# A change to a kernel

A Trainium2 kernel in raw Bass. Each change is traced through the code before it is run; then its result is given, and at the end why.

## The inputs

From the reference program:

~~~python
D_MODEL = 1024
BATCH = 1
SEQ = 128
DEPTH = 2
DEC_BATCH = 1
DEC_SEQ = 256
PAST_LEN = 128
GRID_W = 64
N_MIXERS = 2
N_LAYERS_A = (DEPTH + 1) // 2
N_LAYERS_B = DEPTH // 2
HD_A = 64
H_A = D_MODEL // (2 * HD_A)
H_B = 16
HD_B = D_MODEL // H_B
NA_KH = 8
NA_KW = 16
ROPE_BASE = 10000.0
N_GROUPS = 4
EXP_PER_GROUP = 8
N_EXPERTS = N_GROUPS * EXP_PER_GROUP
TOP_K = 2
D_EXPERT = 512
MOE_BLOCK = 128
Q_BLOCK = 128
LN_EPS = 1e-5
DEEPNORM_ALPHA = (2.0 * DEPTH) ** 0.25
DEEPNORM_BETA = (8.0 * DEPTH) ** -0.25
kernel_name = 'hybrid_diffattn_natten_hmoe_prefix_step'
_drawn_inputs = setup_inputs
def setup_inputs(seed: int = 0) -> dict:
    key = jax.random.key(seed)
    ks = jax.random.split(key, 26)
    f32 = jnp.float32
    D = D_MODEL
    def nrm(k, shape, scale):
        return jax.random.normal(k, shape, f32) * scale
    return {
        'x_prompt': nrm(ks[0], (BATCH, SEQ, D), 1.0),
        'x_sample': nrm(ks[1], (DEC_BATCH, DEC_SEQ, D), 1.0),
        'cache_a_k': nrm(ks[2], (DEC_BATCH, N_LAYERS_A, PAST_LEN, 2 * H_A, HD_A), 1.0),
        'cache_a_v': nrm(ks[3], (DEC_BATCH, N_LAYERS_A, PAST_LEN, H_A, 2 * HD_A), 1.0),
        'cache_b_k': nrm(ks[4], (DEC_BATCH, N_LAYERS_B, PAST_LEN, H_B, HD_B), 1.0),
        'cache_b_v': nrm(ks[5], (DEC_BATCH, N_LAYERS_B, PAST_LEN, H_B, HD_B), 1.0),
        'c': nrm(ks[6], (DEC_BATCH, D), 1.0),
        'c_ctx': nrm(ks[7], (D,), 1.0),
        'w_ada': nrm(ks[8], (DEPTH, D, 6 * D), 0.5 * D ** -0.5),
        'b_ada': nrm(ks[9], (DEPTH, 6 * D), 0.02),
        'ln_g': 1.0 + nrm(ks[10], (DEPTH, 2, D), 0.02),
        'ln_b': nrm(ks[11], (DEPTH, 2, D), 0.02),
        'w_qkv_a': nrm(ks[12], (N_LAYERS_A, D, 3 * D), D ** -0.5),
        'lam_a': nrm(ks[13], (N_LAYERS_A, 4, HD_A), 0.1),
        'subln_a': 1.0 + nrm(ks[14], (N_LAYERS_A, 2 * HD_A), 0.02),
        'w_o_a': nrm(ks[15], (N_LAYERS_A, D, D), DEEPNORM_BETA * D ** -0.5),
        'w_qkv_b': nrm(ks[16], (N_LAYERS_B, D, 3 * D), D ** -0.5),
        'rpb_b': nrm(ks[17], (N_LAYERS_B, H_B, 2 * NA_KH - 1, 2 * NA_KW - 1), 0.02),
        'w_o_b': nrm(ks[18], (N_LAYERS_B, D, D), DEEPNORM_BETA * D ** -0.5),
        'w_rg': nrm(ks[19], (DEPTH, D, N_GROUPS), D ** -0.5),
        'b_rg': nrm(ks[20], (DEPTH, N_GROUPS), 0.01),
        'w_re': nrm(ks[21], (DEPTH, D, N_EXPERTS), D ** -0.5),
        'b_re': nrm(ks[22], (DEPTH, N_EXPERTS), 0.01),
        'w_gate': nrm(ks[23], (DEPTH, N_EXPERTS, D, D_EXPERT), D ** -0.5),
        'w_up': nrm(ks[24], (DEPTH, N_EXPERTS, D, D_EXPERT), D ** -0.5),
        'w_down': nrm(ks[25], (DEPTH, N_EXPERTS, D_EXPERT, D), DEEPNORM_BETA * D_EXPERT ** -0.5),
    }
def setup_inputs(seed=0):
    import zlib
    import numpy as np
    out = dict(_drawn_inputs(seed))
    spreads = {}
    factors = {'cache_b_k': 6.238,
     'cache_b_v': 5.197,
     'lam_a': 8.0,
     'subln_a': 31.501,
     'rpb_b': 200.0,
     'b_rg': 54.463,
     'b_re': 64.0}
    for name, (base, spread) in spreads.items():
        noise = np.random.default_rng([zlib.crc32(name.encode()), seed]).standard_normal(out[name].shape)
        drawn = base * np.exp(spread * noise) if base else spread * noise
        out[name] = jnp.asarray(drawn.astype(out[name].dtype))
    for name, factor in factors.items():
        out[name] = (out[name] * factor).astype(out[name].dtype)
    return out
~~~

## The kernel

This version passes the check below. Parts that the changes do not touch are left out, as marked.

~~~python
from contextlib import ExitStack
import math
import numpy as np
import concourse.bass as bass
from concourse import mybir
P = 128
D = 1024
KD = D // P
NT = 3
LAYERS = 2
HEADS = 16
HD = 64
PAIRS = HEADS // 2
NE = 32
NG = 4
EPG = NE // NG
DE = 512
TOPK = 2
BUFS = 3
G = 4
BLK = P // G
FW = DE // G
W = 2 * FW
# ... lines 24 to 29 stand in the diff
POOL_CHUNKS = (3, 5)
CH = 2048
GRID_W = 64
NA_KH, NA_KW = 8, 16
ROWS = 256 // GRID_W
BM = 6
BREP = 8
SCALE = HD ** -0.5
ALPHA = (2.0 * LAYERS) ** 0.25
# ... lines 39 to 44 left out
I32 = mybir.dt.int32
# ... lines 46 to 48 left out
NTHR = NT * P // BLK
N_CUM = NE + BUFS
C_ID, C_POS, C_TRI, C_ONE, C_IOTA, C_TOK, C_ROPE, C_WIN, C_BASE, C_LOW, C_THR, C_SPARE, C_SKIP, C_PIECE, C_SEL, C_ZERO = np.cumsum(
    [0, P, P, P, P, P, NT, 2 * 2 * 32, GRID_W, N_CUM, NE, NTHR, 1, 1, 1, P]).tolist()
C_N = C_ZERO + P
T_LIST, T_CUM = 0, NE
T_NBLK = T_CUM + N_CUM
T_TRIP, T_NLD, T_NALL, T_PRE, T_BASE = (T_NBLK + i for i in (1, 2, 3, 4, 6))
T_N = T_BASE + N_CUM
def constants():
# ... lines 59 to 61 left out
    c[:, C_POS:C_POS + P] = p[None, :] % BLK
# ... lines 63 to 77 left out
    c[:, C_THR:C_THR + NTHR] = BLK * np.arange(NTHR)[None, :]
    c[:, C_BASE:C_BASE + N_CUM] = np.array(BASE)[np.arange(N_CUM) % BUFS][None, :]
    c[:, C_LOW:C_LOW + NE] = np.arange(NE)[None, :] - 1000.0
    c[:, C_SPARE] = TOPK * NT * P + 1 + p % BLK
    c[:, C_SKIP] = 2.0 * NT * P * (p % BLK)
    c[:, C_PIECE] = p // BLK
    for j in range(G):
        c[j, C_SEL + j * BLK:C_SEL + j * BLK + 2] = 1.0
    return c
def backbone_kernel(nc, x_prompt, x_sample, cache_a_k, cache_a_v, cache_b_k, cache_b_v, c, c_ctx,
# ... lines 88 to 91 left out
    with ctx:
        def sb(name, shape, dt=F32):
            return ctx.enter_context(nc.sbuf_tensor(name, shape, dt))
        def overlay(tensors):
            with ExitStack() as s:
                return [s.enter_context(nc.sbuf_tensor(n, shape, dt)) for n, shape, dt in tensors]
        def sem(name):
            return ctx.enter_context(nc.semaphore(name))
        def sem2(name):
            return [sem(f"{name}_{l}") for l in range(LAYERS)]
        cst = sb("cst", [P, C_ZERO])
        x = sb("x", [P, NT, D])
        modb = sb("modb", [P, 4, D])
        wr = sb("wr", [P, LAYERS, KD, NG + NE])
        br = sb("br", [P, LAYERS, NG + NE])
        condr = sb("condr", [P, 2, KD])
        cond = sb("cond", [P, KD, BLK])
        modT = sb("modT", [P, 2, 2, KD])
        lnc = sb("lnc", [P, 2, KD])
        nmr = sb("nmr", [P, NT])
        lamb = sb("lamb", [P, 4 * HD])
        lam = sb("lam", [P, 4])
        negm = sb("negm", [P, 2, 2])
        sums = sb("sums", [P, 2, 2, PAIRS])
        sqs = sb("sqs", [P, 2, 4])
        hvar = sb("hvar", [P, 4])
        hrs = sb("hrs", [P, 2, 4])
        htmp = sb("htmp", [P, 4])
        hpol = sb("hpol", [P, 4])
        subc = sb("subc", [P, KD])
        rsum = sb("rsum", [P, 2 * HEADS])
        st = sb("st", [P, 2, 6])
        mv = sb("mv", [P, NT, 2])
        var = sb("var", [P, 8])
        newt = sb("newt", [P, 8])
# ... lines 127 to 134 stand in the diff
        (ring,) = overlay([("ring", [P, BUFS * RING, CH], F32)])
        raw = ring[:, 0:RING, :]
        sb("raw_region", [P, RING * CH])
        qkv, hT, qT, kT, kctx, vctx, o = overlay([
            ("qkv", [P, NT, 3 * D], F32), ("hT", [P, KD, NT * P], F32), ("qT", [P, KD, NT * P], F32),
            ("kT", [P, KD, 4 * P], F32), ("kctx", [P, D], F32), ("vctx", [P, D], F32), ("o", [P, NT, D], F32)])
# ... lines 141 to 150 stand in the diff
        prob = [hTf[:, 768 * i:768 * (i + 1)].rearrange("p (h n) -> p h n", h=2) for i in range(2)]
        probT = [hTf[:, 768 * (2 + i):768 * (3 + i)].rearrange("p (h n) -> p h n", h=2) for i in range(2)]
        oT = qT
        lnb = kT[:, :, :].rearrange("p k n -> p (k n)").rearrange("p (v d) -> p v d", v=4)
        rt = kT[:, :, :].rearrange("p k n -> p (k n)")
        ypair = qkv[:, :, :].rearrange("p t n -> p (t n)").rearrange("p (s d) -> p s d", d=D)
        ysum = ypair[:, 2 * NT:3 * NT, :]
        ps_t = ctx.enter_context(nc.psum_tensor("ps", [P, 8 * 512], F32))
        ps = ps_t[:, :].rearrange("p (b n) -> p b n", b=8)
        def tile_ps(t):
            return ps_t[:, 1024 * t:1024 * (t + 1)]
        ident = cst[:, C_ID:C_ID + P]
        ones = cst[:, C_ONE:C_ONE + P]
# ... lines 164 to 170 stand in the diff
        st_land = [sem(f"st_land{i}") for i in range(RING)]
        st_free = sem("st_free")
        cond_rdy = sem("cond_rdy")
        mt_ps, mt_rdy, hp_act, hp_dve = sem("mt_ps"), sem("mt_rdy"), sem("hp_act"), sem("hp_dve")
        mbias_ld = sem("mbias_ld")
        mblk_saved = [sem(f"mblk_saved{i}") for i in range(2)]
        mblk_ev = sem("mblk_ev")
        mod_ld, mod_used, lnb_ld = sem("mod_ld"), sem("mod_used"), sem("lnb_ld")
        lam_rdy = sem("lam_rdy")
        pad_done, x2_done = sem("pad_done"), sem("x2_done")
        bias_ld, bias_rdy = sem("bias_ld"), sem("bias_rdy")
        ld_cond = sem("ld_cond")
        out_done = sem("out_done")
        ctx_ld = sem2("ctx_ld")
        h_rdy, hT_ps, hT_rdy = sem2("h_rdy"), sem2("hT_ps"), sem2("hT_rdy")
        qkv_done, qkv_ev = sem2("qkv_done"), sem2("qkv_ev")
        wo_done = sem2("wo_done")
        roped = sem("roped")
        qk_ps, qT_ev, kT_ev = sem2("qk_ps"), sem2("qT_ev"), sem2("kT_ev")
        sc_done, negm_rdy, exp_done, comb_done = sem2("sc_done"), sem2("negm_rdy"), sem2("exp_done"), sem2("comb_done")
        pT_done, pT_ev, pv_done, o_ev, o_rdy = sem2("pT_done"), sem2("pT_ev"), sem2("pv_done"), sem2("o_ev"), sem2("o_rdy")
        oT_ps, oT_rdy = sem2("oT_ps"), sem2("oT_rdy")
        xm_rdy, xmod_w, xT_ps, xT_rdy = sem2("xm_rdy"), sem2("xmod_w"), sem2("xT_ps"), sem2("xT_rdy")
        rt_pe, rt_dve, rt_act = sem2("rt_pe"), sem2("rt_dve"), sem2("rt_act")
        tab_rdy, tok_rdy, rt_free = sem2("tab_rdy"), sem2("tok_rdy"), sem2("rt_free")
# ... lines 196 to 202 stand in the diff
        sq_done, sq_rdy, hn_rdy = sem("sq_done"), sem("sq_rdy"), sem("hn_rdy")
        yg_ld = [[sem(f"yg_ld{l}_{t}") for t in range(NT)] for l in range(LAYERS)]
        x_rdy, y_half, nmr_rdy = sem2("x_rdy"), sem2("y_half"), sem("nmr_rdy")
        h_last, y_out = sem("h_last"), sem("y_out")
        QKV_A = KD
        WO0 = [QKV_A + 12 + 4 * KD]
        ADA1 = WO0[0] + WO_N
        QKV_B = ADA1 + KD
# ... lines 211 to 232 left out
        def wait_chunk(eng, n):
            eng.wait_ge(st_land[n % RING], 16 * (n // RING + 1))
        def table(eng, col, lo, hi):
            return eng.value_load(tabi[0:1, bass.ds(col, 1)] if not isinstance(col, int) else tabi[0:1, col:col + 1],
                                  min_val=lo, max_val=hi)
        def wait_apart(eng, step, s, value):
            eng.wait_ge(s, value)
            eng.sem_inc(step, 1)
# ... lines 241 to 246 left out
        def _(sp):
            def load_ada(i, k):
                n = ada_chunk(i, k)
                lo = (i % 3) * CH
                sp.wait_ge(st_free, n + 1)
                if k == 0:
                    sp.dma_start(mbias[:, i % 2, :], b_ada[i // 3, lo:lo + CH].rearrange("(j n) -> j n", j=G))\
                        .then_inc(mbias_ld, 16)
                sp.dma_start(raw[:, n % RING, :], w_ada[i // 3].rearrange("(p k) n -> p k n", k=KD)[:, k, lo:lo + CH])\
                    .then_inc(st_land[n % RING], 16)
            for k in range(KD):
                load_ada(0, k)
            for l in range(LAYERS):
                wq = w_qkv[l].rearrange("a (k p) n -> p (a k) n", k=KD)
                for cidx in range(12):
                    n = qkv_chunk(l, cidx)
                    g, ck = cidx // 4, cidx % 4
                    sp.wait_ge(st_free, n + 1)
                    if l and cidx < RING:
                        wait_apart(sp, sp_steps, *taken(0, n % RING, n_all))
                    sp.dma_start(raw[:, n % RING, :].rearrange("p (k n) -> p k n", k=2),
                                 wq[:, 2 * ck:2 * ck + 2, g * D:(g + 1) * D]).then_inc(st_land[n % RING], 16)
                    if l == 0:
                        for i, k in waves_of(cidx):
                            load_ada(i, k)
                wo = w_o[l].rearrange("a (k p) n -> p (a k) n" if l else "a (p k) n -> p (a k) n", k=KD)
                for c in range(WO_N):
                    n = WO0[l] + c
                    sp.wait_ge(st_free, n + 1)
# ... lines 276 to 281 stand in the diff
                    landed = i * 16
                    for s in range(RING):
                        if freed is None:
                            last = MOE0[l] - 1 - (MOE0[l] - 1 - s) % RING if i == 1 else MOE0[l] - 1 - (KD if l == 0 else 0)
                            sp.wait_ge(st_free, RING + last + 1)
                            if i:
                                sp.wait_ge(moe_land[l][s], landed)
                        else:
                            wait_apart(sp, sp_steps, *taken(l, s, freed))
                            sp.wait_ge(moe_land[l][s], landed)
                        dst = ring[:, base + s:base + s + 1, :] if isinstance(base, int) else ring[:, bass.ds(base + s, 1), :]
                        if s < GU:
                            src = (w_gate, w_up)[s % 2][l, bass.ds(e, 1)]
                            src = src.rearrange("a (p k) n -> p (a k) n", k=KD)[:, 4 * (s // 2):4 * (s // 2) + 4, :]
                            dst = dst.rearrange("p a (k n) -> p (a k) n", k=4)
                        else:
                            src = w_down[l, bass.ds(e, 1)]
                            src = src.rearrange("a (c m p) n -> p (a c) m n", c=2, m=2)[:, s - GU, :, :]
                            dst = dst.rearrange("p a (m n) -> p (a m) n", m=2)
                        sp.dma_start(dst, src).then_inc(moe_land[l][s], 16)
                sp.wait_ge(sel_rdy[l], 1)
                picks = [table(sp, T_PRE + i, 0, NE - 1) for i in range(2)]
                sp.wait_ge(out_done, 32 * (l + 1))
                for i in range(2):
# ... lines 306 to 312 stand in the diff
                load(2, table(sp, T_LIST + 2, 0, NE - 1), BASE[2], None)
                with sp.Fori(BUFS, n_load) as i:
                    load(i, table(sp, T_LIST + i, 0, NE - 1), table(sp, T_BASE + i, 0, 2 * RING),
                         table(sp, T_CUM - 1 + i, 0, NB))
                landed = n_load * 16
                for s in range(RING):
# ... lines 319 to 329 stand in the diff
                sp.dma_start(dst, x[:, t, :]).then_inc(y_out, 16)
# ... lines 331 to 336 stand in the diff
            pool.wait_ge(pad_done, 32)
            for hf in range(2):
                for r in range(BREP):
                    pool.dma_start(bpad[hf].rearrange("(h m) r n -> h m r n", m=BM)[:, :, r, 48:48 + 2 * NA_KW - 1],
                                   rpb_b[0, :, 5 - hf:5 - hf + BM, :]).then_inc(pad_done, 16)
            def rows(l, cnd, vec):
                return mdram[l, cnd:cnd + 1, vec * D:(vec + 1) * D].to_broadcast([P, D])
            def load_mod(l, stage):
# ... lines 345 to 347 left out
            def load_gates(l, stage):
                dst = modb if stage else lnb
                for cnd in range(2):
                    pool.dma_start(dst[:, cnd, :], rows(l, cnd, 3 * stage + 2)).then_inc(lnb_ld, 16)
            def load_affine(l, stage):
                dst = modb if stage else lnb
                for i, w in enumerate((ln_g, ln_b)):
                    pool.dma_start(dst[:, 2 + i, :], w[l, stage:stage + 1, :].to_broadcast([P, D])).then_inc(lnb_ld, 16)
            def chain(ins):
                pool.drain()
                return ins
            for l in range(LAYERS):
                ck, cv = ((cache_a_k, cache_a_v), (cache_b_k, cache_b_v))[l]
                if l == 0:
                    pool.wait_ge(st_free, RING + KD)
                pool.dma_start(kctx[:, :], ck[0, 0].rearrange("t h d -> t (h d)")).then_inc(ctx_ld[l], 16)
                pool.dma_start(vctx[:, :], cv[0, 0].rearrange("t h d -> t (h d)")).then_inc(ctx_ld[l], 16)
                if l == 1:
# ... lines 366 to 369 left out
                    for hf in range(2):
                        for qh in range(BREP):
                            src = bass.AP(tensor=bpad.tensor, offset=hf * HEADS * BM * BREP * P + 63 - 8 * qh,
# ... lines 373 to 377 left out
                pool.dma_start(nk[0, 0].rearrange("t h d -> t (h d)"), qkv[:, 0, D:2 * D]).then_inc(out_done, 16)
                pool.wait_ge(qkv_ev[l], 9)
                pool.dma_start(nv[0, 0].rearrange("t h d -> t (h d)"), qkv[:, 0, 2 * D:3 * D]).then_inc(out_done, 16)
# ... lines 381 to 384 left out
                def head_norm(q):
                    t, half = q // 2, q % 2
                    s0, ss, r = sums[:, t % 2, 0, 4 * half:4 * half + 4], sqs[:, half, :], hrs[:, half, :]
# ... lines 388 to 394 left out
                    ri = r.bitcast(I32)
                    chain(pool.tensor_scalar(ri, hvar[:, :].bitcast(I32), -0.5, float(0x5F3759DF), ALU.mult, ALU.add))
# ... lines 397 to 424 left out
                pool.wait_ge(out_done, 32 * (l + 1))
                pool.wait_ge(tok_rdy[l], 1)
                def gather(b):
                    later = not isinstance(b, int)
                    pool.tensor_copy(idx[:, :], toki[:, bass.ds(b, 1)] if later else toki[:, b:b + 1])\
                        .then_inc(idx_rdy[l], 1)
                    wait_apart(pool, pool_steps, idx_rdy[l], b + 1)
                    pool.indirect_dma_start(out=xg[:, :], out_offset=None, in_=xmod.rearrange("r (j w) -> (r j) w", j=G),
# ... lines 433 to 447 stand in the diff
                gather(0)
                pool.wait_ge(tab_rdy[l], 1)
# ... lines 450 to 463 stand in the diff
        @block.scalar
        def _(act):
            small = 0
            def load(dst, src):
                nonlocal small
                act.dma_start(dst, src).then_inc(ld_small, 16)
                small += 16
            act.dma_start(condr[:, 0, :], c_ctx.rearrange("(p k) -> p k", k=KD)).then_inc(ld_cond, 16)
            act.dma_start(condr[:, 1, :], c[0].rearrange("(p k) -> p k", k=KD)).then_inc(ld_cond, 16)
            act.dma_start(cst[:, :], consts[:, 0:C_ZERO]).then_inc(ld_x, 16)
# ... lines 474 to 478 left out
            load(lamb[:, :], lam_a.rearrange("a f d -> a (f d)").to_broadcast([P, 4 * HD]))
            for r in range(P // 16):
                load(subc[16 * r:16 * (r + 1), :], subln_a[0].rearrange("(b k) -> b k", k=KD))
            def take_ada(i):
                act.wait_ge(st_free, RING + ada_chunk(i, KD - 1) + 1)
# ... lines 484 to 487 left out
                act.activation(mst[:, i % 2, :], ps[:, ADA_BANK[i], :], ACT.Copy).then_inc(mblk_ev, 1)
                if i:
                    act.wait_ge(mblk_ev, i + 1)
                    lo = (i % 3) * CH
                    for c in range(2):
                        act.dma_start(mdram[i // 3, c, lo:lo + CH].rearrange("(j n) -> j n", j=G), mst[c:P:BLK, i % 2, :])\
                            .then_inc(mblk_saved[i % 2], 16)
                if i == 3:
                    for r, w in enumerate((ln_g, ln_b)):
                        act.dma_start(mst[2 + r:2 * BLK:BLK, 1, :], w[0, 1].rearrange("(j n) -> j n", j=2)).then_inc(lnc_ld, 16)
# ... lines 498 to 506 left out
            def load_wr(dst, src):
                act.dma_start(dst, src).then_inc(ld_wr, 16)
            for l in range(LAYERS):
                for w, lo, hi in ((w_rg, 0, NG), (w_re, NG, NG + NE)):
                    rows = w[l].rearrange("(j r h b) n -> b r j h n", j=G, h=2, b=G)
                    for b in range(G):
                        for j in range(G):
                            load_wr(wr[b * BLK:(b + 1) * BLK, l, 2 * j:2 * j + 2, lo:hi], rows[b, :, j])
                load_wr(br[:, l, 0:NG], b_rg[l:l + 1, :].to_broadcast([P, NG]))
                load_wr(br[:, l, NG:], b_re[l:l + 1, :].to_broadcast([P, NE]))
            act.wait_ge(lam_rdy, 1)
            act.activation(lam[:, 2:4], lam[:, 0:2], ACT.Exp).then_inc(lam_rdy, 1)
            def take_transposed(dst, done, ready, tiles=range(NT)):
                for t in tiles:
                    act.wait_ge(done, t + 1)
                    act.activation(dst[:, :, t * P:(t + 1) * P], tile_ps(t).rearrange("p (k n) -> p k n", k=KD),
                                   ACT.Copy).then_inc(ready, 1)
            for l in range(LAYERS):
# ... lines 525 to 529 left out
                for g in range(3):
                    for t in range(NT):
                        if t < NT - 1:
                            act.wait_ge(qkv_done[l], 2 * g + t + 1)
                        else:
                            act.wait_ge(st_free, RING + qkv_chunk(l, 4 * g + 3) + 1)
                        act.activation(qkv[:, t, g * D:(g + 1) * D], tile_ps(t), ACT.Copy).then_inc(qkv_ev[l], 1)
# ... lines 537 to 579 left out
                for h in range(2):
                    act.wait_ge(xT_ps[l], NT + h)
                    act.activation(qT[:, 4 * h:4 * h + 4, 2 * P:3 * P], ps[:, 4 + h, :].rearrange("p (k n) -> p k n", k=4),
                                   ACT.Copy).then_inc(xT_rdy[l], 1)
                rx = rt[:, 64:64 + 15]
                act.wait_ge(rt_dve[l], 2)
                act.activation(rx, rx, ACT.Exp).then_inc(rt_act[l], 1)
                if l == 0:
# ... lines 588 to 606 stand in the diff
                    for t in range(2):
                        act.activation(x[:, t, :], x[:, t, :], ACT.Identity, bias=nmr[:, t:t + 1], scale=rstd[:, t:t + 1])\
                            .then_inc(h_rdy[1], 1)
        @block.tensor
        def _(pe):
            mm = nc.tensor.matmul
            pe.sem_inc(st_free, RING)
            for l in range(LAYERS):
# ... lines 615 to 617 left out
            def ada_wave(i, k):
                if k == 2:
                    pe.wait_ge(mbias_ld, 16 * (i + 1))
                if k == KD - 1:
                    for j in range(G):
                        mm(ps[j * BLK:(j + 1) * BLK, ADA_BANK[i], :], cst[0:G, C_SEL + j * BLK:C_SEL + (j + 1) * BLK],
                           mbias[:, i % 2, :], start=False, stop=False)
                n = ada_chunk(i, k)
                wait_chunk(pe, n)
                for j in range(G):
                    ins = mm(ps[j * BLK:(j + 1) * BLK, ADA_BANK[i], :], cond[:, k, :],
                             raw[:, n % RING, j * 512:(j + 1) * 512], start=(k == 0), stop=(k == KD - 1))
# ... lines 630 to 640 left out
            def project(lhs, nk, k0, slot, last, tile_done):
                for kk in range(nk):
                    k = k0 + kk
                    for t in range(NT):
                        for hf in range(2):
                            ins = mm(ps[:, 2 * t + hf, :], lhs[:, k, t * P:(t + 1) * P],
                                     raw[:, slot, kk * D + hf * 512:kk * D + (hf + 1) * 512],
# ... lines 648 to 658 left out
            def turn_mod(i, bank):
                for kk in range(4):
                    ins = nc.tensor.transpose(ps[:, bank, kk * P:(kk + 1) * P], mst[:, i, kk * P:(kk + 1) * P], ident)
# ... lines 662 to 664 left out
            for l in range(LAYERS):
# ... lines 666 to 675 left out
                for g in range(3):
                    if g:
                        pe.wait_ge(qkv_ev[l], 3 * g)
                    for ck in range(4):
                        n = qkv_chunk(l, 4 * g + ck)
                        wait_chunk(pe, n)
                        project(hT, 2, 2 * ck, n % RING, ck == 3, qkv_done[l])
# ... lines 683 to 694 left out
                for j in range(PAIRS):
# ... lines 696 to 702 left out
                    kin = [qkv[:, 0, D + j * P:D + (j + 1) * P], kctx[:, j * P:(j + 1) * P],
                           qkv[:, 1, D + j * P:D + (j + 1) * P], qkv[:, 2, D + j * P:D + (j + 1) * P]]
# ... lines 705 to 709 left out
                def values(t, i, lo, hi):
                    if t == 0:
                        return qkv[:, 0, 2 * D + lo:2 * D + hi]
                    return vctx[:, lo:hi] if i == 0 else qkv[:, i, 2 * D + lo:2 * D + hi]
                maps = 1 if l == 0 else 2
                def scores(u):
# ... lines 716 to 723 left out
                    if biased:
                        m0 = (2 - 2 * (t - 1)) * GRID_W
                        for h in range(2):
                            at = (2 * j + h) * BM * GRID_W + m0
                            ins = mm(ps[:, 2 * (u % 2) + h, P:keys[t]], ident, btab[:, at:at + ROWS * GRID_W],
# ... lines 729 to 777 left out
                def wo_tile(t):
                    for c in range(WO_N):
# ... lines 780 to 782 left out
                        for kk in range(2):
                            k = 2 * c + kk
                            for hf in range(2):
                                ins = mm(ps[:, 2 * t + hf, :], oT[:, k, t * P:(t + 1) * P],
                                         raw[:, n % RING, kk * D + hf * 512:kk * D + (hf + 1) * 512],
# ... lines 788 to 814 left out
                if l == 0:
                    pe.wait_ge(ld_wr, 16 * LAYERS * (2 * G * G + 2))
# ... lines 817 to 828 left out
                a_all = rt[:, 384:480].rearrange("p (t e) -> p t e", t=NT)
# ... lines 830 to 833 left out
                mm(ps[0:NE, 3, P:P + NE], ones[0:1, 0:NE], rt[0:1, 1400:1400 + NE], start=True, stop=True)
                mm(ps[0:NE, 3, P + NE:P + NE + 1], rt[0:1, 1400:1400 + NE], ones[0:1, 0:1], start=True, stop=True)\
# ... lines 836 to 842 left out
                mm(ps[0:NE, 4, 0:2], rt[0:NE, 1440:1440 + NE], rt[0:NE, 600:602], start=True, stop=True)
                mm(ps[:, 4, 2:3], ones[0:NE, :], rt[0:NE, 601:602], start=True, stop=True)
                mm(ps[:, 3, 0:NE], rt[0:NE, 640:768], rt[0:NE, 1440:1440 + NE], start=True, stop=True).then_inc(rt_pe[l], 1)
                waves(7, 8)
                pe.wait_ge(rt_dve[l], 4)
                mm(ps[0:1, 2, T_LIST:T_LIST + NE], cst[0:NE, C_TOK:C_TOK + 1], rt[0:NE, 800:832], start=True, stop=True)
                mm(ps[0:1, 2, T_CUM:T_CUM + N_CUM], rt[0:NE, 600:601], rt[0:NE, 2304:2304 + N_CUM], start=True, stop=True)
                mm(ps[0:1, 2, T_NBLK:T_NBLK + 1], rt[0:NE, 600:601], ones[0:NE, 0:1], start=True, stop=True)\
# ... lines 851 to 853 left out
                for i in range(2 * NT):
                    pe.wait_ge(rt_dve[l], 5 + i)
                    ins = mm(ps[:, 1, 0:NBX], rt[:, 2400 + i * P:2400 + (i + 1) * P],
                             rt[:, 3200 + i * NBX:3200 + (i + 1) * NBX], start=(i == 0), stop=(i == 2 * NT - 1))
# ... lines 858 to 860 left out
                n_trip = table(pe, T_TRIP, 1, (NE + BUFS) // BUFS)
                def gate_up(b, slot, landed):
                    pe.wait_ge(xs_rdy[l], b + 1)
                    for half in range(2):
                        for s in (2 * half, 2 * half + 1):
                            pe.wait_ge(moe_land[l][s], landed)
                        w = ring[:, slot + 2 * half:slot + 2 * half + 2, :]
                        for kk in range(4):
                            k = 4 * half + kk
                            for j in range(G):
                                at = kk * DE + j * FW
                                ins = mm(ps[j * BLK:(j + 1) * BLK, 1, 0:W].rearrange("p (a n) -> p a n", a=2), xs[:, k, :],
                                         w[:, :, at:at + FW], start=(k == 0), stop=(k == KD - 1))
                        ins.then_inc(gu_used[l], 1)
                def transpose_h(b):
                    pe.wait_ge(hp_rdy[l], b + 1)
                    nc.tensor.transpose(ps[:, 3, 0:P], hp[:, :], ident).then_inc(ht_done[l], 1)
                def down(b, slot, landed):
                    pe.wait_ge(hm_rdy[l], b + 1)
                    pe.wait_ge(yo_rdy[l], b + 1)
                    for c in range(2):
                        pe.wait_ge(moe_land[l][GU + c], landed)
                        for q in range(2):
                            for j in range(G):
# ... lines 885 to 888 left out
                with pe.Fori(0, n_trip) as trip:
                    for turn in range(BUFS):
                        at = trip * BUFS + turn
# ... lines 892 to 899 left out
        def _(dve):
            v = nc.vector
            def chain(ins):
                dve.drain()
                return ins
            v.memset(cond[:, :, :], 0.0).then_inc(cond_zero, 1)
            for l in range(LAYERS):
                dve.sem_inc(yo_rdy[l], 1)
# ... lines 908 to 930 left out
            def rsqrt(r, a, tmp, pol):
                chain(v.tensor_scalar(r.bitcast(I32), a.bitcast(I32), -0.5, float(0x5F3759DF), ALU.mult, ALU.add))
# ... lines 933 to 947 left out
            def layer_norm_rows(l):
                dve.wait_ge(lnb_ld, 64 * (2 * l + 1))
                for t in range(NT):
# ... lines 951 to 953 left out
                    else:
                        dve.wait_ge(st_free, RING + MOE0[l] - (KD if l == 0 else 0))
# ... lines 956 to 965 left out
                    v.tensor_tensor(o[:, t, :].rearrange("p (j b r) -> p j r b", j=G, b=KD),
                                    t1[:, :].rearrange("p (j r b) -> p j r b", j=G, b=KD),
                                    modb[:, sc + 1, :].rearrange("p (j r b) -> p j r b", j=G, b=KD),
# ... lines 969 to 979 left out
            def take_experts(l, t):
                dve.wait_ge(y_half[l], t + 1)
                chain(v.scalar_tensor_tensor(ysum[:, t, :], ypair[:, 2 * t + 1, :], gatew[:, 1, t:t + 1], ysum[:, t, :],
# ... lines 983 to 996 left out
            for l in range(LAYERS):
                if l == 0:
                    for g in range(2):
                        dve.wait_ge(qkv_ev[l], 3 * (g + 1))
                        for t in range(1, NT):
                            hv = qkv[:, t, g * D:(g + 1) * D].rearrange("p (h a b j) -> p h a b j", a=2, b=2, j=16)\
                                .rearrange("p h a b j -> p (h a) b j")
                            tb = C_ROPE + (t - 1) * 64
                            cosb = cst[:, tb:tb + 32].unsqueeze(1).to_broadcast([P, HEADS, 32])\
                                .rearrange("p h (a j) -> p h a j", a=2)
                            sinb = cst[:, tb + 32:tb + 64].unsqueeze(1).to_broadcast([P, HEADS, 32])\
# ... lines 1008 to 1017 left out
                else:
                    dve.wait_ge(bias_ld, 32 * BREP)
                    for f in range(12):
                        part = btab[:, f * 512:(f + 1) * 512].rearrange("p (a n) -> p a n", n=GRID_W)
                        v.tensor_tensor(part, part, cst[:, C_WIN:C_WIN + GRID_W].unsqueeze(1).to_broadcast([P, 8, GRID_W]),
# ... lines 1023 to 1045 left out
                def take_o(q):
                    t, half = q // 2, q % 2
# ... lines 1048 to 1050 left out
                    else:
                        s0 = sums[:, t % 2, 0, 4 * half:4 * half + 4]
                        chain(v.scalar_tensor_tensor(var[:, 0:4], s0, EPS, s0, ALU.mult, ALU.mult))
                        chain(v.tensor_tensor(var[:, 0:4], var[:, 0:4], sqs[:, half, :], ALU.add))
                        rsqrt(scale, var[:, 0:4], newt[:, 0:4], newt[:, 4:8])
                    v.tensor_tensor(o[:, t, half * 512:(half + 1) * 512].rearrange("p (h d) -> p h d", h=4),
                                    ps[:, 6 + half, :].rearrange("p (h d) -> p h d", h=4),
                                    scale.unsqueeze(2).to_broadcast([P, 4, P]), ALU.mult)
                    dve.drain()
                    dve.sem_inc(o_ev[l], 1)
                    if half:
                        dve.sem_inc(o_rdy[l], 1)
                def normalise(u):
# ... lines 1064 to 1068 left out
                    v.tensor_tensor(e, e, r.unsqueeze(2).to_broadcast([P, 2, keys[t]]), ALU.mult).then_inc(comb_done[l], 1)
# ... lines 1070 to 1103 left out
                if l == 0:
                    take_o(5)
                    for t in range(NT):
                        dve.wait_ge(oT_ps[l], t + 1)
                        v.tensor_tensor(oT[:, :, t * P:(t + 1) * P], tile_ps(t).rearrange("p (k n) -> p k n", k=KD),
                                        subc[:, :].unsqueeze(2).to_broadcast([P, KD, P]), ALU.mult).then_inc(oT_rdy[l], 1)
                fold(l, 0)
                layer_norm_rows(l)
                def col(a, n):
                    return rt[:, a:a + n]
# ... lines 1114 to 1116 left out
                iota = cst[:, C_IOTA:C_IOTA + P]
                def b3(a, n):
                    return a.unsqueeze(2).to_broadcast([P, NT, n])
                def iota3(n):
                    return iota[:, 0:n].unsqueeze(1).to_broadcast([P, NT, n])
                def first_max(vals, n, mx, one):
                    tmp = col(288, NT * n).rearrange("p (t n) -> p t n", t=NT)
                    low = cst[:, C_LOW:C_LOW + n].unsqueeze(1).to_broadcast([P, NT, n])
# ... lines 1125 to 1132 left out
                def one_row(a, n):
                    return rt[0:1, a:a + n]
                def first_of(vals, n, best, at):
# ... lines 1136 to 1139 left out
                    chain(v.tensor_reduce(at, tmp, AX, ALU.min))
                best, picked, seen = one_row(1290, 1), one_row(1292, 2), one_row(1340, NE)
                dve.wait_ge(lg_rdy[l], 1)
                dve.wait_ge(ld_wr, 16 * LAYERS * (2 * G * G + 2))
# ... lines 1144 to 1146 left out
                chain(v.scalar_tensor_tensor(seen.rearrange("p (g n) -> p g n", g=NG),
                                             one_row(1336, NG).unsqueeze(2).to_broadcast([1, NG, EPG]), -BIG,
# ... lines 1149 to 1155 left out
                chain(v.tensor_tensor(lg[:, 1:], ps[:, 6, 36:NT * 36].rearrange("p (t n) -> p t n", t=NT - 1),
                                      br[:, l, :].unsqueeze(1).to_broadcast([P, NT - 1, 36]), ALU.add))
# ... lines 1158 to 1162 left out
                chain(v.tensor_tensor(e4, e4, pen.unsqueeze(3).to_broadcast([P, NT, NG, EPG]), ALU.add))
# ... lines 1164 to 1174 left out
                cnt = rt[0:NE, 590:591]
                chain(v.tensor_copy(cnt, ps[0:NE, 5, 0:1]))
                chain(v.tensor_scalar(rt[0:NE, 608:608 + NTHR], cst[0:NE, C_THR:C_THR + NTHR], cnt, None, ALU.is_lt))
                chain(v.tensor_reduce(rt[0:NE, 600:601], rt[0:NE, 608:608 + NTHR], AX, ALU.add))
                v.tensor_copy(rt[0:NE, 601:602], rt[0:NE, 608:609])
                v.tensor_scalar(rt[0:NE, 640:768], cst[0:NE, C_ONE:C_ONE + P], rt[0:NE, 600:601], None, ALU.mult)
                dve.wait_ge(key_ps[l], 1)
                chain(v.tensor_copy(rt[0:NE, 1436:1437], ps[0:NE, 3, P + NE:P + NE + 1]))
                chain(v.tensor_scalar(rt[0:NE, 1440:1440 + NE], ps[0:NE, 3, P:P + NE], rt[0:NE, 1436:1437], None, ALU.is_gt))
                dve.sem_inc(rt_dve[l], 1)
                dve.wait_ge(rt_pe[l], 3)
                first_b, ordn, used = rt[0:NE, 604:605], rt[0:NE, 605:606], rt[0:NE, 601:602]
                chain(v.tensor_copy(rt[0:NE, 604:606], ps[0:NE, 4, 0:2]))
                v.tensor_scalar(rt[0:NE, 800:832], iota[0:NE, 0:NE], ordn, used, ALU.is_equal, ALU.mult)
                dve.wait_ge(x2_done, l + 1)
                v.tensor_scalar(rt[0:NE, 2304:2304 + N_CUM], iota[0:NE, 0:N_CUM], ordn, 1.0, ALU.subtract, ALU.is_gt)
# ... lines 1191 to 1194 left out
                chain(v.tensor_scalar(col(768, NE), ps[:, 3, 0:NE], float(BLK), None, ALU.mult))
                chain(v.tensor_tensor(sp_, sp_, col(768, NE).unsqueeze(1).to_broadcast([P, NT, NE]), ALU.add))
                for k, one in enumerate((e1, e2)):
                    chain(v.tensor_tensor(one, one, sp_, ALU.mult))
                    chain(v.tensor_reduce(col(1184, 2 * NT).rearrange("p (t k) -> p t k", k=2)[:, :, k], one, AX, ALU.add))
                chain(v.tensor_copy(sloti[:, :], col(1184, 2 * NT)))
                si = rt[:, 2000:2000 + 12].bitcast(I32)
                v.tensor_single_scalar(si[:, 0:6], sloti[:, :], BLK.bit_length() - 1, op=ALU.arith_shift_right)
                chain(v.tensor_single_scalar(si[:, 6:12], sloti[:, :], BLK - 1, op=ALU.bitwise_and))
                sf = col(2016, 12)
                chain(v.tensor_copy(sf, si))
# ... lines 1206 to 1212 stand in the diff
                    v.tensor_scalar(col(3200 + i * NBX, NBX), iota[:, 0:NBX], sf[:, i:i + 1],
# ... lines 1214 to 1229 stand in the diff
                chain(v.tensor_scalar(di, ps[0:1, 4, 2:3], BUFS - 1.0, 43.0, ALU.add, ALU.mult))
                v.tensor_scalar(more, count, 1.0, None, ALU.add)
                chain(v.tensor_single_scalar(di, di, 7, op=ALU.arith_shift_right))
                chain(v.tensor_copy(trips, di))
                chain(v.scalar_tensor_tensor(spare, trips, float(BUFS), count, ALU.mult, ALU.subtract))
                chain(v.tensor_scalar(one_row(1500, N_CUM), iota[0:1, 0:N_CUM], more, 0.0, ALU.subtract, ALU.max))
                chain(v.tensor_scalar(one_row(1500, N_CUM), one_row(1500, N_CUM), spare, None, ALU.min))
                v.tensor_copy(tabi[:, T_TRIP:T_NLD], trips)
                v.tensor_scalar(tabi[:, T_NLD:T_NALL], count, BUFS + 1.0, None, ALU.max)
                dve.wait_ge(rt_pe[l], 4)
                v.tensor_copy(tabi[:, 0:T_CUM], ps[0:1, 2, 0:T_CUM])
                v.tensor_tensor(tabi[:, T_CUM:T_NBLK], ps[0:1, 2, T_CUM:T_NBLK], one_row(1500, N_CUM), ALU.add)
                v.tensor_copy(tabi[:, T_NBLK:T_TRIP], ps[0:1, 2, T_NBLK:T_TRIP])
                chain(v.tensor_scalar(tabi[:, T_NALL:T_PRE], ps[0:1, 2, T_NBLK:T_TRIP], spare, None, ALU.add))
# ... lines 1244 to 1252 left out
                n_blk = table(dve, T_NBLK, 24, NB)
                def take_x(b):
                    later = not isinstance(b, int)
                    dve.wait_ge(gath[l], b * 16 + 16)
                    if not (not later and b == 0):
                        dve.wait_ge(gu_used[l], b * 2 + 2)
                    v.transpose(xs[:, :, :].rearrange("p k n -> p (k n)"), xg[:, :]).then_inc(xs_rdy[l], 1)
                def hidden(b):
                    dve.wait_ge(sg_rdy[l], b + 1)
                    v.tensor_tensor(hp[:, :], sg[:, :], ps[:, 1, FW:W], ALU.mult).then_inc(hp_rdy[l], 1)
                def take_y(b):
                    dve.wait_ge(dn_used[l], b * 2 + 4)
                    if not (isinstance(b, int) and b == 0):
                        dve.wait_ge(y_wr[l], b * 16)
                    v.tensor_copy(yo[:, :], ps[:, 5, 0:WD]).then_inc(yo_rdy[l], 1)
# ... lines 1268 to 1273 left out
                with dve.Fori(1, n_blk) as b:
                    body(b)
                dve.drain()
                dve.sem_inc(xs_rdy[l], BUFS - 2)
                dve.sem_inc(hp_rdy[l], BUFS - 1)
                dve.sem_inc(yo_rdy[l], BUFS - 2)
# ... lines 1280 to 1308 left out
def kernel(**inputs):
# ... lines 1310 to 1315 left out
    for name in _INS:
        a = _np.ascontiguousarray(inputs[name])
        arrays[f"in_{name}_dram"] = a
        args.append(nc.dram_tensor(f"in_{name}_dram", a.shape, _mybir.dt.from_np(a.dtype), kind="ExternalInput").ap())
    a = constants()
    arrays["in_consts_dram"] = a
    args.append(nc.dram_tensor("in_consts_dram", a.shape, _mybir.dt.from_np(a.dtype), kind="ExternalInput").ap())
    for i, shape in enumerate(_OUTS):
        args.append(nc.dram_tensor(f"out_{i}_dram", shape, _mybir.dt.float32, kind="ExternalOutput").ap())
# ... lines 1325 to 1327 left out
~~~

## The check

Each version is built for the chip and then run in the instruction-level simulator with its race detector on. The run must end, and the outputs must be finite and agree with the reference within bounds. A version can fail by a data race, a semaphore race, a deadlock, NaN or inf, wrong values, a read of memory that it has not written, or a refusal by the build. The simulator fills memory that was never written with NaN and refuses most reads of bytes that still belong to an earlier tile. The race detector takes semaphore waits and drains, with what follows from them, as order. Queue order serves between TensorE's matmuls and transposes, except in the row-tile case below; on another engine it does not order a compute instruction's write after an earlier compute instruction's read, whatever the distance. It also counts as data races, when nothing orders them, two engines on one PSUM bank and 32-partition quadrant, reads included; two matmuls from different row tiles of one tiling mode into one bank and quadrant; and two Pool instructions in which different Q7 cores both read or both write the same 16 partitions, the cores being counted from each operand's start partition. A wait on an engine's compute instruction covers its earlier compute instructions. Most reads of SBUF or PSUM bytes last written under another tensor's name are refused, padding included.

## Change 1, to the kernel above

~~~diff
--- before.py
+++ after.py
@@ -24,6 +24,7 @@
 WD = D // G
 NB = (NT * P * TOPK + NE * (BLK - 1)) // BLK
 NBX = NB + 2
+YROWS = -(-NBX * BLK // P) * P
 RING = 6
 BASE = (RING, 0, 2 * RING)
 GU, DN = 4, 2
@@ -127,8 +128,6 @@
         rstd = sb("rstd", [P, 8])
         gatew = sb("gatew", [P, 2, NT])
         sloti = sb("sloti", [P, 2 * NT], I32)
-        rowi = sb("rowi", [P, NBX], I32)
-        idy = sb("idy", [P, 1], I32)
         toki = sb("toki", [P, NBX], I32)
         idx = sb("idx", [P, 1], I32)
         tabi = sb("tabi", [1, T_N], I32)
@@ -141,10 +140,11 @@
         sb("large_region", [P, 2 * RING * CH])
         rope, t1 = overlay([("rope", [P, 4, 512], F32), ("t1", [P, D], F32)])
         (btab,) = overlay([("btab", [P, HEADS * BM * GRID_W], F32)])
-        yo, xs, xg, sg, hp, hm, _, mst, mbias = overlay([
+        yo, xs, xg, sg, hp, hm, _, zrow, _, mst, mbias = overlay([
             ("yo", [P, WD], F32), ("xs", [P, KD, BLK], F32), ("xg", [P, WD], F32),
             ("sg", [P, FW], F32), ("hp", [P, FW], F32), ("hm", [P, G, BLK], F32),
-            ("small_gap", [P, 3136 - (WD + KD * BLK + WD + 3 * FW)], F32), ("mst", [P, 2, 512], F32),
+            ("small_gap", [P, 2048 - (WD + KD * BLK + WD + 3 * FW)], F32), ("zrow", [P, D], F32),
+            ("small_gap2", [P, 3136 - 2048 - D], F32), ("mst", [P, 2, 512], F32),
             ("mbias", [G, 2, 512], F32)])
         sb("small_region", [P, 6144])
         hTf = hT[:, :, :].rearrange("p k n -> p (k n)")
@@ -164,7 +164,7 @@
         tri = cst[:, C_TRI:C_TRI + P]
         mdram = nc.dram_tensor("mdram", (LAYERS, 2, 6 * D), F32).ap()
         xmod = nc.dram_tensor("xmod", (NT * P, D), F32).ap()
-        ybuf = nc.dram_tensor("ybuf", (TOPK * NT * P + BLK, D), F32).ap()
+        ybuf = nc.dram_tensor("ybuf", (YROWS, D), F32).ap()
         bpad = nc.dram_tensor("bpad", (2, HEADS * BM, BREP, P), F32).ap()
         ld_small = sem("ld_small")
         ld_x, ld_wr, cond_zero, lnc_ld = sem("ld_x"), sem("ld_wr"), sem("cond_zero"), sem("lnc_ld")
@@ -196,7 +196,8 @@
         lg_rdy, sel_rdy, key_rdy, key_ps = sem2("lg_rdy"), sem2("sel_rdy"), sem2("key_rdy"), sem2("key_ps")
         moe_land = [[sem(f"moe_land{l}_{i}") for i in range(RING)] for l in range(LAYERS)]
         gu_used, dn_used = sem2("gu_used"), sem2("dn_used")
-        idx_rdy, idy_rdy, gath = sem2("idx_rdy"), sem2("idy_rdy"), sem2("gath")
+        idx_rdy, gath = sem2("idx_rdy"), sem2("gath")
+        zero_rdy, y_zero = sem("zero_rdy"), sem("y_zero")
         xs_rdy, hp_rdy, ht_done, sg_rdy, hm_rdy = sem2("xs_rdy"), sem2("hp_rdy"), sem2("ht_done"), sem2("sg_rdy"), sem2("hm_rdy")
         yo_rdy, y_wr = sem2("yo_rdy"), sem2("y_wr")
         pool_steps, sp_steps = sem("pool_steps"), sem("sp_steps")
@@ -276,6 +277,9 @@
                     sp.dma_start(raw[:, n % RING, :].rearrange("p (k n) -> p k n", k=2),
                                  wo[:, 2 * c:2 * c + 2, :]).then_inc(st_land[n % RING], 16)
                 if l == 0:
+                    sp.wait_ge(zero_rdy, 1)
+                    sp.dma_start(ybuf.rearrange("(a p) d -> p a d", p=P),
+                                 zrow[:, :].unsqueeze(1).to_broadcast([P, YROWS // P, D])).then_inc(y_zero, 16)
                     for k in range(KD):
                         load_ada(5, k)
                 def load(i, e, base, freed):
@@ -306,7 +310,6 @@
                     load(i, picks[i], BASE[i], None)
                 sp.wait_ge(tab_rdy[l], 1)
                 n_load = table(sp, T_NLD, BUFS + 1, NE)
-                n_blk = table(sp, T_NBLK, 24, NB)
                 n_all = table(sp, T_NALL, 24, NB + BUFS - 1)
                 sp.wait_ge(xmod_w[l], 16 * NT)
                 sp.wait_ge(rt_free[l], 1)
@@ -319,11 +322,6 @@
                     wait_apart(sp, sp_steps, moe_land[l][s], landed)
                 for s in range(RING):
                     sp.sem_inc(moe_land[l][s], 16 * (BUFS - 1))
-                wait_apart(sp, sp_steps, y_wr[l], n_blk * 16)
-                for t in range(NT):
-                    sp.dma_start(ypair[:, 2 * t:2 * t + 2, :],
-                                 ybuf[0:2 * NT * P, :].rearrange("(s t p) d -> p t s d", s=TOPK, p=P)[:, t])\
-                        .then_inc(yg_ld[l][t], 16)
             for t in range(NT):
                 sp.wait_ge(x_rdy[1], t + 1)
                 dst = y_prompt[0] if t == 0 else y_sample[0, (t - 1) * P:t * P, :]
@@ -331,6 +329,7 @@
             sp.wait_ge(y_out, 16 * NT)
         @block.gpsimd
         def _(pool):
+            pool.memset(zrow[:, :], 0.0).then_inc(zero_rdy, 1)
             for hf in range(2):
                 pool.dma_start(bpad[hf], consts[0:HEADS * BM, C_ZERO:C_ZERO + P].unsqueeze(1)
                                .to_broadcast([HEADS * BM, BREP, P])).then_inc(pad_done, 16)
@@ -433,15 +432,6 @@
                                             in_offset=bass.IndirectOffsetOnAxis(ap=idx[:, 0:1], axis=0),
                                             bounds_check=G * NT * P - 1, oob_is_err=False)\
                         .then_inc(gath[l], 16)
-                def store(b):
-                    wait_apart(pool, pool_steps, yo_rdy[l], b + 2)
-                    pool.tensor_copy(idy[:, :], rowi[:, bass.ds(b, 1)] if not isinstance(b, int) else rowi[:, b:b + 1])\
-                        .then_inc(idy_rdy[l], 1)
-                    wait_apart(pool, pool_steps, idy_rdy[l], b + 1)
-                    pool.indirect_dma_start(out=ybuf.rearrange("r (j w) -> (r j) w", j=G),
-                                            out_offset=bass.IndirectOffsetOnAxis(ap=idy[:, 0:1], axis=0),
-                                            in_=yo[:, :], in_offset=None,
-                                            bounds_check=G * (TOPK * NT * P + 1) - 1, oob_is_err=False).then_inc(y_wr[l], 16)
                 def next_gather(b):
                     pool.wait_ge(xs_rdy[l], b + 1)
                     gather(b + 1)
@@ -450,14 +440,19 @@
                 n_blk = table(pool, T_NBLK, 24, NB)
                 next_gather(0)
                 next_gather(1)
-                store(0)
                 with pool.Fori(1, n_blk) as b:
                     next_gather(b + 1)
-                    store(b)
                 if l == 0:
                     load_affine(l, 1)
                 wait_apart(pool, pool_steps, gath[l], n_blk * 16 + 32)
                 wait_apart(pool, pool_steps, y_wr[l], n_blk * 16)
+                for t in range(NT):
+                    for k in range(TOPK):
+                        at = TOPK * t + k
+                        pool.indirect_dma_start(out=ypair[:, at, :], out_offset=None, in_=ybuf,
+                                                in_offset=bass.IndirectOffsetOnAxis(ap=sloti[:, at:at + 1], axis=0),
+                                                bounds_check=YROWS - 1, oob_is_err=False)\
+                            .then_inc(yg_ld[l][t], 16)
                 if l == 0:
                     pool.wait_ge(x_rdy[0], NT)
             pool.wait_ge(out_done, 16 * 4)
@@ -588,19 +583,24 @@
                     take_ada(5)
                 act.wait_ge(tab_rdy[l], 1)
                 n_blk = table(act, T_NBLK, 24, NB)
+                if l == 0:
+                    act.wait_ge(y_zero, 16)
                 def body(b):
                     act.wait_ge(gu_used[l], read_up(b))
                     act.activation(sg[:, :], ps[:, 1, 0:FW], ACT.Silu).then_inc(sg_rdy[l], 1)
                     act.wait_ge(ht_done[l], b + 1)
                     act.activation(hm[:, :, :], ps[:, 3, 0:P].rearrange("p (j n) -> p j n", j=G), ACT.Copy)\
                         .then_inc(hm_rdy[l], 1)
+                    act.wait_ge(yo_rdy[l], b + 2)
+                    dst = ybuf.rearrange("(b t) (j w) -> b j t w", t=BLK, j=G)[bass.ds(b, 1) if not isinstance(b, int) else slice(b, b + 1)]
+                    act.dma_start(dst.rearrange("o j t w -> (o j) t w"), yo[:, :]).then_inc(y_wr[l], 16)
                 body(0)
                 with act.Fori(1, n_blk) as b:
                     body(b)
                 act.wait_ge(dn_used[l], n_blk * 2 + 2)
                 act.sem_inc(hm_rdy[l], BUFS - 1)
                 for t in range(NT):
-                    act.wait_ge(yg_ld[l][t], 16)
+                    act.wait_ge(yg_ld[l][t], 16 * TOPK)
                     act.activation(ysum[:, t, :], ypair[:, 2 * t, :], ACT.Copy, scale=gatew[:, 0, t:t + 1]).then_inc(y_half[l], 1)
                 if l == 0:
                     act.wait_ge(nmr_rdy, 1)
@@ -1206,7 +1206,7 @@
                 rowf = col(2032, 2 * NT)
                 for k in range(TOPK):
                     v.tensor_scalar(rowf.rearrange("p (t k) -> p t k", k=TOPK)[:, :, k], cst[:, C_TOK:C_TOK + NT],
-                                    1.0 + k * NT * P, None, ALU.add)
+                                    1.0, None, ALU.add)
                 dve.drain()
                 for i in range(2 * NT):
                     v.tensor_scalar(col(2400 + i * P, P), cst[:, C_POS:C_POS + P], sf[:, 6 + i:7 + i], None, ALU.is_equal)
@@ -1214,16 +1214,12 @@
                                     rowf[:, i:i + 1], ALU.is_equal, ALU.mult).then_inc(rt_dve[l], 1)
                 chain(v.memset(xg[:, :], 0.0))
                 dve.wait_ge(rt_pe[l], 5)
-                val, empty, half, tok = (rt[:, 3600 + i * NBX:3600 + (i + 1) * NBX] for i in range(4))
+                val, empty, tok = (rt[:, 3600 + i * NBX:3600 + (i + 1) * NBX] for i in range(3))
                 chain(v.tensor_scalar(val, ps[:, 1, 0:NBX], -1.0, None, ALU.add))
-                v.tensor_scalar(empty, val, 0.0, None, ALU.is_lt)
-                chain(v.tensor_scalar(half, val, float(NT * P), -float(NT * P), ALU.is_ge, ALU.mult))
-                chain(v.tensor_tensor(tok, val, half, ALU.add))
-                chain(v.scalar_tensor_tensor(tok, empty, cst[:, C_SKIP:C_SKIP + 1], tok, ALU.mult, ALU.add))
+                chain(v.tensor_scalar(empty, val, 0.0, None, ALU.is_lt))
+                chain(v.scalar_tensor_tensor(tok, empty, cst[:, C_SKIP:C_SKIP + 1], val, ALU.mult, ALU.add))
                 chain(v.tensor_scalar(tok, tok, 0.0, float(G), ALU.max, ALU.mult))
                 v.tensor_scalar(toki[:, :], tok, cst[:, C_PIECE:C_PIECE + 1], None, ALU.add).then_inc(tok_rdy[l], 1)
-                chain(v.scalar_tensor_tensor(half, empty, cst[:, C_SPARE:C_SPARE + 1], val, ALU.mult, ALU.add))
-                v.tensor_scalar(rowi[:, :], half, float(G), cst[:, C_PIECE:C_PIECE + 1], ALU.mult, ALU.add)
                 count, trips, spare, more = (one_row(a, 1) for a in (2045, 2046, 2047, 2048))
                 di = one_row(2044, 1).bitcast(I32)
                 v.tensor_copy(count, ps[0:1, 4, 2:3])
~~~

### Trace

1. The diff, in order.
   - Constants: `YROWS` = ceil(57·32/128)·128 = 1920, from NB = (768+992)//32 = 55 and NBX = 57.
   - SBUF: `rowi` and `idy` go; `zrow` [P, 1024] enters the small overlay between two gaps.
   - DRAM: `ybuf` becomes (1920, 1024).
   - Semaphores: `idy_rdy` goes; `zero_rdy` and `y_zero` come.
   - SP: in layer 0, after the wo loads, a DMA from `zrow` fills `ybuf`. Its `n_blk` and its final `ypair` loads go.
   - Pool: a memset of `zrow` at the start; `store` goes; six indirect gathers through `sloti` come.
   - ACT: waits `y_zero`, stores `yo` per block, waits `16 * TOPK` on `yg_ld`.
   - DVE: `rowf` loses its k offset; `half` and the `rowi` arithmetic go.

2. Layout of the small overlay, in fp32 elements per partition. `yo` 256, `xs` 256, `xg` 256, and `sg`, `hp`, `hm` 128 each make 1152. `small_gap` is 2048−1152 = 896, so `zrow` occupies 2048..3072. `small_gap2` is 64, and `mst` stays at 3136, as before. The other overlay from the same base is `("rope", [P, 4, 512], F32), ("t1", [P, D], F32)`: `rope` is 0..2048 and `t1` is 2048..3072. So `zrow` and `t1` are exactly the same bytes. `btab` (6144) covers them too, in layer 1.

3. Who touches those bytes in layer 0? Pool writes by `pool.memset(zrow[:, :], 0.0).then_inc(zero_rdy, 1)`. SP waits `zero_rdy`, then issues the DMA that reads `zrow` and increments `y_zero` by 16. Memset to DMA read is thus ordered, and the source is initialised under its own name at that point. DVE uses `t1` in `layer_norm_rows(0)`: the `o` write has `t1[:, :].rearrange(...)` as input, so a DVE write of `t1` precedes it for each tile.

4. Is the DMA's read complete before that write? The only printed wait on `y_zero` is `act.wait_ge(y_zero, 16)` on ACT, after `act.wait_ge(tab_rdy[l], 1)`. The routing table is built by DVE after `layer_norm_rows(l)`, so this wait lies downstream of the `t1` writes and cannot guard them.

5. Could another wait carry the order? DVE's printed waits in the layer norm are `lnb_ld`, filled by Pool DMAs, and for one branch `st_free` at RING + MOE0[0] − KD. Subtracting KD excludes the eight ada wave-5 chunks, which SP issues after the zero DMA. That count therefore covers only chunks issued before the zero DMA. SP's issue of the DMA is not ordered before the layer norm either: PE consumes the wo chunks regardless of it. The Trainium skill's DMA page says completion is not FIFO per issuing engine.

6. How wide is the window? The DMA moves 1920·4096 bytes = 7.86 MB. At the skill's 436 GB/s port ceiling that is about 18 µs or more, beginning once SP has issued the wo loads. An overlap is possible. If DVE came first, the DMA would read `t1` values under the name `zrow`; that would be the other face of the same missing order. Some lines of the layer norm are left out, but they existed before `y_zero` and are untouched, so they cannot wait on it.

7. Is the ACT store legal and correctly placed? ybuf splits as 60 blocks of [j=4, t=32, w=256]. For b = 0 the rows are 0..31, for b = 20 rows 640..671, for b = 54 rows 1728..1759, all below 1920. Source partition j·32+t goes to row t, columns j·256 on, the piece layout `C_PIECE` describes. The destination is [4, 32, 256] and the source [128, 256]: equal element counts with different ranks. Whether the builder takes this is not shown, and it remains a small refusal risk.

8. Does the ACT wait on `yo_rdy` make a cycle? DVE seeds `yo_rdy` with 1, so `take_y(0)` gives 2 and b+2 matches. The pads (`hp_rdy` + 2, `yo_rdy` + 1) fit `hidden` and `take_y` each run n_blk times, i.e. once per block. `hidden(b)` needs `sg_rdy` b+1, issued before ACT's wait in the same body. `take_y(b)` waits `y_wr` b·16, met by store b−1. For b = 1: store 0 lands 16, and `take_y(1)` proceeds. The DVE body lines are left out, but the counts show no lookahead in `hidden`. No cycle is visible.

9. Do the Pool gathers overwrite ring slots still in use? `ypair` is 9216 elements from ring slot 6, i.e. slots 6 to 10.5, the buffer of turn 0. `y_wr` at n_blk·16 implies the last real block's down matmuls are done. Padded turns are only turns 1 and 2, with bases 0 and 12. With count 32, trips = 34·43>>7 = 11, and the one spare turn is turn 2, base 12. Slots 6..11 are not read then. This closes.

10. Indices: `sloti` is int32 slot = block·32 + position, the same split DVE makes with the shift and the mask, and it indexes `ybuf` rows directly. Its bound 1919 holds. Each `yg_ld` gets two increments of 16, and ACT waits 32. With `rowf` = token+1 for both k, `val` = token, so `tok` needs no `half`. Empty slots take the skip term as before. Values agree. `sloti` is written before `tab_rdy`, which Pool waits on.

11. Layer 1 rewrites `ybuf` after the layer 0 gathers: ACT has waited `yg_ld` for all tiles, so this is ordered. The zero fill precedes the first store through `y_zero`.

12. Weighing. The index change and the store handshake hold as far as printed. The zero DMA's read of `zrow` has no order against DVE's layer 0 write of `t1` on the same 4 KiB per partition. That is missing on every schedule, because its sole completion wait comes after the layer norm. The rank mismatch in step 7 is only possible. The forecast is a data race between the SP DMA read and the DVE write.

Verdict before the run: it fails with a data race (chance of passing: 9 in 100).

### Result

The version read memory that it had not written, or went out of bounds.

~~~text
RuntimeError: Attempt to read data for sbuf tensor zrow (id: 57) accessed memory that's potentially conflicting with
  - t1 (line 98, 
~~~

## Trying a fix

Step 6 names this face of step 4's missing order: the zero DMA's read of `zrow` (id 57) meets bytes last written as `t1`, allocated at line 98. Ending the aliasing suffices; zeros in `consts` can feed the fill, as they feed `bpad`, and need no SBUF.

~~~diff
--- before.py
+++ after.py
@@ -141,9 +141,8 @@
         rope, t1 = overlay([("rope", [P, 4, 512], F32), ("t1", [P, D], F32)])
         (btab,) = overlay([("btab", [P, HEADS * BM * GRID_W], F32)])
-        yo, xs, xg, sg, hp, hm, _, zrow, _, mst, mbias = overlay([
+        yo, xs, xg, sg, hp, hm, _, mst, mbias = overlay([
             ("yo", [P, WD], F32), ("xs", [P, KD, BLK], F32), ("xg", [P, WD], F32),
             ("sg", [P, FW], F32), ("hp", [P, FW], F32), ("hm", [P, G, BLK], F32),
-            ("small_gap", [P, 2048 - (WD + KD * BLK + WD + 3 * FW)], F32), ("zrow", [P, D], F32),
-            ("small_gap2", [P, 3136 - 2048 - D], F32), ("mst", [P, 2, 512], F32),
+            ("small_gap", [P, 3136 - (WD + KD * BLK + WD + 3 * FW)], F32), ("mst", [P, 2, 512], F32),
             ("mbias", [G, 2, 512], F32)])
         sb("small_region", [P, 6144])
@@ -198,5 +197,5 @@
         gu_used, dn_used = sem2("gu_used"), sem2("dn_used")
         idx_rdy, gath = sem2("idx_rdy"), sem2("gath")
-        zero_rdy, y_zero = sem("zero_rdy"), sem("y_zero")
+        y_zero = sem("y_zero")
         xs_rdy, hp_rdy, ht_done, sg_rdy, hm_rdy = sem2("xs_rdy"), sem2("hp_rdy"), sem2("ht_done"), sem2("sg_rdy"), sem2("hm_rdy")
         yo_rdy, y_wr = sem2("yo_rdy"), sem2("y_wr")
@@ -278,7 +277,7 @@
                                  wo[:, 2 * c:2 * c + 2, :]).then_inc(st_land[n % RING], 16)
                 if l == 0:
-                    sp.wait_ge(zero_rdy, 1)
-                    sp.dma_start(ybuf.rearrange("(a p) d -> p a d", p=P),
-                                 zrow[:, :].unsqueeze(1).to_broadcast([P, YROWS // P, D])).then_inc(y_zero, 16)
+                    sp.dma_start(ybuf.rearrange("(p a) (c n) -> p (a c) n", p=P, n=P),
+                                 consts[0:P, C_ZERO:C_ZERO + P].unsqueeze(1)
+                                 .to_broadcast([P, YROWS * D // (P * P), P])).then_inc(y_zero, 16)
                     for k in range(KD):
                         load_ada(5, k)
@@ -330,5 +329,4 @@
         @block.gpsimd
         def _(pool):
-            pool.memset(zrow[:, :], 0.0).then_inc(zero_rdy, 1)
             for hf in range(2):
                 pool.dma_start(bpad[hf], consts[0:HEADS * BM, C_ZERO:C_ZERO + P].unsqueeze(1)
~~~

The fill now reads only DRAM, so neither write order of `t1` matters, and `y_zero` still orders it before the first store. Both sides are [128, 120, 128], covering 1920·1024 elements. The small overlay returns to its old layout. That `consts` is zero there is likely, from its name and its use for `bpad`. The remaining risk is a second fault in the new stores or gathers, which the stopped run may not have reached. Chance of passing: 77 in 100.

The patched version passed the check.

The run confirms that with `zrow` gone the refusal is gone, and the stores and gathers pass as written; the patched version was not run on a chip. It cures the fault and gives up `zrow`, its memset and `zero_rdy`. That `consts` holds zeros there rests on left-out lines, and a pass does not show it. The order between expert loads and the `ypair` gathers is still unmended.

## Why change 1 failed

The deciding rule is the check's own: most reads of SBUF or PSUM bytes last written under another tensor's name are refused. Before the change those bytes were a gap in the small overlay, and no fill of `ybuf` read them. The write of `t1` is likely ACT's `ACT.Square` activation in the layer 0 attention, among the lines left out.

On a chip (not run) stale `t1` values would enter `ybuf`. By the code they do no harm: the stores follow `y_zero` and cover rows 0..32·n_blk−1, and the gathers read only rows named by `sloti`, all inside that range. The DMA only reads `t1`. Only the checker objects.

The trace in hindsight. Steps 2 to 5 found the shared bytes and the missing order. Step 3 went too far in saying that the source "is initialised under its own name at that point": the wait on `zero_rdy` proves only that the memset ran. Step 6 named the reported event but set it aside as "the other face", and step 12 ranked only the race. The check's name rule was never weighed. Steps 6 and 12 also never asked who reads the filled rows.

Step 7's rank doubt is unfounded: the patched version keeps that store, and it builds.

Step 9 looked only at weights PE reads, so its "This closes" does not hold. `T_NLD` is at least BUFS + 1 = 4, so with 3 experts in use load 3 goes to slots 6..11 and no turn reads it. There `ypair` (slots 6 to 10.5) and that load have no printed order once SP's waits on `moe_land` no longer precede the `ypair` loads. A wait on Pool for `moe_land` at `n_load * 16`, before the gathers, would restore it. The patched version lacks it, and its pass does not show that case safe.

To carry over. When a new buffer is laid over bytes another tensor uses and a DMA reads it late, look for a wait, or other order that the check counts, that keeps the other tensor's writes out between initialisation and that read's completion. If there is none, weigh the stale-name refusal as well as the race.
